# A change to a kernel

A Trainium2 kernel in Tile for eight cores. Each change is traced through the code before it is run; then its result is given, and at the end why.

## The inputs

From the reference program:

~~~python
D_MODEL = 2048
BATCH = 1
SEQ = 256
DEPTH = 2
HEAD_DIM = 128
N_Q_HEADS = 12
N_KV_HEADS = 4
GROUP = N_Q_HEADS // N_KV_HEADS
N_MEM_HEADS = 4
MEM_LEN = 256
WINDOW = 128
SW_BLOCK = 128
MOBA_BLOCK = 256
MOBA_TOPK = 3
MOBA_Q_CHUNK = 16
D_FF = 4 * D_MODEL
N_A_LAYERS = DEPTH // 2
N_B_LAYERS = DEPTH - N_A_LAYERS
ALPHA = (2 * DEPTH) ** 0.25
BETA = (8 * DEPTH) ** -0.25
LN_EPS = 1e-5
NEG_INF = -1e30
Q_W = N_Q_HEADS * HEAD_DIM
KV_W = N_KV_HEADS * HEAD_DIM
MQ_W = N_MEM_HEADS * HEAD_DIM
MIX_W = Q_W + MQ_W
IN_A_W = Q_W + 2 * KV_W + MQ_W
kernel_name = "yoco_swa_sink_moba_memory_deepnorm"
_drawn_inputs = setup_float32
def setup_float32(seed: int = 0) -> dict:
    key = jax.random.key(0)
    ks = jax.random.split(key, 12)
    nrm = jax.random.normal
    s = D_MODEL ** -0.5
    x = nrm(ks[0], (BATCH, SEQ, D_MODEL), jnp.float32)
    mem = nrm(ks[1], (BATCH, MEM_LEN, D_MODEL), jnp.float32)
    col_a = jnp.concatenate([jnp.ones((Q_W + KV_W,)), jnp.full((KV_W,), BETA),
                             jnp.ones((MQ_W,))]).astype(jnp.float32)
    w_in_a = nrm(ks[2], (N_A_LAYERS, D_MODEL, IN_A_W), jnp.float32) * s * col_a
    sinks_a = nrm(ks[3], (N_A_LAYERS, N_Q_HEADS), jnp.float32) * 0.5
    w_q_b = nrm(ks[4], (N_B_LAYERS, D_MODEL, MIX_W), jnp.float32) * s
    col_kv = jnp.concatenate([jnp.ones((KV_W,)), jnp.full((KV_W,), BETA)]).astype(jnp.float32)
    w_kv_shared = nrm(ks[5], (D_MODEL, 2 * KV_W), jnp.float32) * s * col_kv
    col_m = jnp.concatenate([jnp.ones((MQ_W,)), jnp.full((MQ_W,), BETA)]).astype(jnp.float32)
    w_mem_kv = nrm(ks[6], (DEPTH, D_MODEL, 2 * MQ_W), jnp.float32) * s * col_m
    w_o = nrm(ks[7], (DEPTH, MIX_W, D_MODEL), jnp.float32) * (MIX_W ** -0.5) * BETA
    w_up = nrm(ks[8], (DEPTH, D_MODEL, D_FF), jnp.float32) * s
    w_down = nrm(ks[9], (DEPTH, D_FF, D_MODEL), jnp.float32) * (D_FF ** -0.5) * BETA
    ln_g = 1.0 + 0.02 * nrm(ks[10], (DEPTH, 2, D_MODEL), jnp.float32)
    ln_b = 0.02 * nrm(ks[11], (DEPTH, 2, D_MODEL), jnp.float32)
    return {"x": x, "mem": mem, "w_in_a": w_in_a, "sinks_a": sinks_a, "w_q_b": w_q_b,
            "w_kv_shared": w_kv_shared, "w_mem_kv": w_mem_kv, "w_o": w_o,
            "w_up": w_up, "w_down": w_down, "ln_g": ln_g, "ln_b": ln_b}
def setup_float32(seed=0):
    import zlib
    import numpy as np
    out = dict(_drawn_inputs(seed))
    spreads = {}
    factors = {'mem': 4.319, 'sinks_a': 8.0, 'w_mem_kv': 3.655}
    for name, (base, spread) in spreads.items():
        noise = np.random.default_rng([zlib.crc32(name.encode()), seed]).standard_normal(out[name].shape)
        drawn = base * np.exp(spread * noise) if base else spread * noise
        out[name] = __import__('jax').numpy.asarray(drawn.astype(out[name].dtype))
    for name, factor in factors.items():
        out[name] = (out[name] * factor).astype(out[name].dtype)
    return out
def setup_inputs():
    return {k: jnp.asarray(v).astype(jnp.bfloat16) for k, v in setup_float32(0).items()}
~~~

## The kernel

This version passes the check below.

~~~python
import numpy as np
import ml_dtypes
import concourse.bass as bass
from concourse import mybir
BF = mybir.dt.bfloat16
F32 = mybir.dt.float32
ALU = mybir.AluOpType
ACTF = mybir.ActivationFunctionType
ALPHA = 4.0 ** 0.25
EPS = 1e-5
SCALE = 128.0 ** -0.5
GROUPS = [list(range(8))]
DEPTH_Q = 3
KORD = list(range(0, 16, 2)) + list(range(1, 16, 2))
def input_shard_spec():
    c = ("core_a", "core_b", "hbm")
    return {
        "mem": (None, None, c),
        "w_up": (None, None, c),
        "w_down": (None, c, None),
    }
def _tables():
    slopes = (2.0 ** (-8.0 * np.arange(1, 13) / 12.0)).astype(np.float32)
    per = np.zeros((8, 128, 6), np.float32)
    sel = np.zeros((8, 13, 2), np.float32)
    for r in range(8):
        p, par = r // 2, r % 2
        ha = 3 * p + 2 * par
        pair = [slopes[ha], np.float32(0.0) if par else slopes[3 * p + 1]]
        for i in range(2):
            hi = pair[i].astype(ml_dtypes.bfloat16).astype(np.float32)
            per[r, :, 2 * i] = -hi
            per[r, :, 2 * i + 1] = -(pair[i] - hi)
        per[r, :, 4] = 1.0 - par
        per[r, :, 5] = par
        sel[r, ha, 0] = -1.0
        sel[r, 12 if par else 3 * p + 1, 1] = -1.0
    q = np.arange(128)[:, None]
    k = np.arange(128)[None, :]
    neg = -1e33
    cur = np.where(q >= k, -(q - k), neg).astype(np.float32)
    prev_w = np.where(k > q, -(q + 128 - k), neg).astype(np.float32)
    prev_c = (-(q + 128 - k)).astype(np.float32)
    d0 = np.concatenate([cur, np.full((128, 128), neg)], 1)
    dw = np.concatenate([prev_w, cur], 1)
    dc = np.concatenate([prev_c, cur], 1)
    ident = np.eye(128)
    gsel = np.zeros((128, 128))
    gsel[np.arange(128) // 16, np.arange(128)] = 1.0
    cb = np.concatenate([ident, gsel, d0, dw, dc], 1).astype(ml_dtypes.bfloat16)
    tok = np.arange(128) % 16
    bm = (tok[:, None] == tok[None, :]).astype(np.float32) / 2048.0
    return per, sel.astype(ml_dtypes.bfloat16), cb, bm
def kernel(tc, ins, outs):
    nc = tc.nc
    V, S, T, SP, G = nc.vector, nc.scalar, nc.tensor, nc.sync, nc.gpsimd
    per_np, sel_np, cb_np, bm_np = _tables()
    per_d = nc.inline_tensor(per_np, name="tab_per")
    sel_d = nc.inline_tensor(sel_np, name="tab_sel")
    cb_d = nc.inline_tensor(cb_np, name="tab_cb")
    bm_d = nc.inline_tensor(bm_np, name="tab_bm")
    pid = SP.partition_id()
    par = pid % 2
    pr = pid // 2
    prs = {"T": None, "S": None, "V": None}
    for e, eng in (("T", T), ("S", S), ("V", V)):
        prs[e] = eng.snap(eng.partition_id() // 2).with_bounds(min_val=0, max_val=3)
    ha = SP.snap(pid + pr + par).with_bounds(min_val=0, max_val=11)
    x = ins["x"]
    with (
        tc.sbuf_pool(name="w", bufs=1) as wp,
        tc.sbuf_pool(name="act", bufs=1) as ap,
        tc.sbuf_pool(name="wk", bufs=2) as wk,
        tc.psum_pool(name="ps", bufs=1) as ps,
    ):
        paced = []
        def dma(out, in_, cost=1):
            ins_ = SP.dma_start(out=out, in_=in_)
            paced.append(ins_)
            if len(paced) > DEPTH_Q:
                tc.add_manual_dep(
                    ins_.ins,
                    paced[-1 - DEPTH_Q].ins.name,
                    mybir.DependencyInfo(mybir.DependencyClass.Sync, mybir.DependencyReason.DATA),
                    reason="bound the queue ahead of exchanges",
                )
            return ins_
        def load(shape, dt, src, name, pool=ap):
            t = pool.tile(shape, dt, name=name)
            SP.dma_start(out=t[:], in_=src)
            return t
        memn = ap.tile([128, 2, 256], BF, name="memn")
        ident_t = ap.tile([128, 128], BF, name="ident")
        ident = ident_t[:]
        xn = [wk.tile([128, 2048], BF, name="y") for b in range(2)]
        def load_x(eng, b):
            for c in range(2):
                eng.dma_start(
                    out=xn[b][:, 1024 * c : 1024 * c + 1024],
                    in_=x[0, 128 * b : 128 * b + 128, 1024 * c : 1024 * c + 1024],
                )
        S.dma_start(out=ident, in_=cb_d[:, 0:128])
        S.dma_start(out=memn[:], in_=ins["mem"][0].rearrange("(h t) c -> t h c", t=128))
        load_x(S, 0)
        S.preload_act_table_set("natural_log_exp_and_others")
        def load_cols(tile_ap, src2d, off):
            for k in range(2):
                dma(
                    tile_ap[:, 8 * k : 8 * k + 8, :],
                    src2d[1024 * k : 1024 * k + 1024, bass.ds(off, 128)].rearrange("(k j) c -> j k c", j=128),
                )
        WA = ins["w_in_a"][0]
        QB = ins["w_q_b"][0]
        KVB = ins["w_kv_shared"]
        offb_a = SP.snap(128 * (3 * pr + 1) + par * (2560 - 128 - 256 * pr)).with_bounds(min_val=128, max_val=2944)
        offb_b = SP.snap(128 * (3 * pr + 1) + par * (1536 - 128 - 256 * pr)).with_bounds(min_val=128, max_val=1920)
        kvo = SP.snap(128 * pr + 512 * par).with_bounds(min_val=0, max_val=896)
        mo = SP.snap(128 * pr + 512 - 512 * par).with_bounds(min_val=0, max_val=896)
        wq, wkv, wm, wo = [], [], [], []
        wup, wdn = [], []
        def load_qkv(l):
            q_ = [wp.tile([128, 16, 128], BF, name=f"wq{l}{i}", tag=f"wq{i}") for i in range(2)]
            kv_ = wp.tile([128, 16, 128], BF, name=f"wkv{l}", tag="wkv")
            qs, ob = (WA, offb_a) if l == 0 else (QB, offb_b)
            load_cols(kv_, WA if l == 0 else KVB, kvo + 1536 if l == 0 else kvo)
            load_cols(q_[0], qs, 128 * ha)
            load_cols(q_[1], qs, ob)
            wq.append(q_)
            wkv.append(kv_)
        def load_mem(l):
            m_ = wp.tile([128, 16, 128], BF, name=f"wm{l}", tag="wm")
            load_cols(m_, ins["w_mem_kv"][l], mo)
            wm.append(m_)
        def load_wo(l):
            o_ = [wp.tile([128, 2048], BF, name=f"wo{l}{i}", tag=f"wo{i}") for i in range(2)]
            for i, off in enumerate((128 * ha, offb_b)):
                for c in range(2):
                    cs = slice(1024 * c, 1024 * c + 1024)
                    dma(o_[i][:, cs], ins["w_o"][l][bass.ds(off, 128), cs])
            wo.append(o_)
        def load_up(l):
            u_ = []
            for c in range(4):
                halves = []
                for hf in range(2):
                    t = wp.tile([128, 8, 256], BF, name=f"wu{l}{c}{hf}", tag=f"wu{c}{hf}")
                    for k in range(2):
                        r0 = 1024 * hf + 512 * k
                        dma(
                            t[:, 4 * k : 4 * k + 4, :],
                            ins["w_up"][l, r0 : r0 + 512, 256 * c : 256 * c + 256].rearrange("(k j) c -> j k c", j=128),
                        )
                    halves.append(t)
                u_.append(halves)
            wup.append(u_)
        def load_down(l):
            d_ = []
            for n in range(4):
                halves = []
                for hf in range(2):
                    t = wp.tile([128, 4, 512], BF, name=f"wd{l}{n}{hf}", tag=f"wd{n}{hf}")
                    for k in range(2):
                        r0 = 512 * hf + 256 * k
                        dma(
                            t[:, 2 * k : 2 * k + 2, :],
                            ins["w_down"][l, r0 : r0 + 256, 512 * n : 512 * n + 512].rearrange(
                                "(k j) c -> j k c", j=128
                            ),
                        )
                    halves.append(t)
                d_.append(halves)
            wdn.append(d_)
        load_mem(0)
        load_x(SP, 1)
        load_qkv(0)
        per = load([128, 6], F32, per_d[bass.ds(pid, 1), :, :].rearrange("o p c -> (o p) c"), "per")
        sel = load([13, 2], BF, sel_d[bass.ds(pid, 1), :, :].rearrange("o p c -> (o p) c"), "sel")
        sk = ap.tile([13, 1], BF, name="sk")
        G.memset(sk[:], -1e30)
        SP.dma_start(out=sk[0:12, :], in_=ins["sinks_a"].rearrange("o h -> h o"))
        cb = load([128, 896], BF, cb_d[:, 128:1024], "cb")
        gsel = cb[:, 0:128]
        dtab = [cb[:, 128 + 256 * i : 384 + 256 * i] for i in range(3)]
        load_wo(0)
        xtok = x[0].rearrange("t (f n) -> t f n", n=256)
        hown = [
            load([128, 256], BF, xtok[bass.ds(16 * pid + 128 * b, 16), :, :].rearrange("t f n -> f t n"), f"hx{b}")
            for b in range(2)
        ]
        bm = load([128, 128], F32, bm_d[:, :], "bm")
        gb_in = ap.tile([8, 4, 2, 256], BF, name="gb_in")
        SP.dma_start(out=gb_in[:, :, 0, :], in_=ins["ln_g"].rearrange("l i (f n) -> f (l i) n", n=256))
        SP.dma_start(out=gb_in[:, :, 1, :], in_=ins["ln_b"].rearrange("l i (f n) -> f (l i) n", n=256))
        load_up(0)
        load_down(0)
        load_mem(1)
        load_qkv(1)
        load_wo(1)
        load_up(1)
        load_down(1)
        def bank(tag, n, shape, dt=F32):
            return ps.tile(shape, dt, tag=tag, name=tag, bufs=n)
        ev, od = per[:, 4:5], per[:, 5:6]
        recv = [[ap.tile([128, 8, 256], BF, name=f"recv{i}{b}")[:] for b in range(2)] for i in range(2)]
        gath1 = ap.tile([128, 2, 2048], BF, name="gath1")
        gath0 = ap.tile([128, 2, 2048], BF, name="gath0")
        gath = [[g_[:, b, :] for b in range(2)] for g_ in (gath0, gath1)]
        xt = gath1[:].rearrange("p b (k t) -> p (b k) t", t=256)
        memt = ap.tile([128, 8, 2, 256], BF, name="memt")
        memt_f = memt[:].rearrange("p r c t -> p r (c t)")
        rmv = ap.tile([128, 8, 256], BF, name="rmv")
        rkv = [ap.tile([128, 8, 128], BF, name=f"rkv{b}") for b in range(2)]
        bufs = recv[0] + recv[1] + [gath0[:], gath1[:], memt[:], rmv[:], rkv[0][:], rkv[1][:]]
        with tc.collective(replica_groups=GROUPS, shared_outs=bufs, sems=30) as cc:
            sems = list(cc.sems)
            def gather(dst, src):
                s = sems.pop(0)
                inc = cc.remote_dma_broadcast_einops(dst, src, remote_sem=s, repeat="R p e -> S p R e")
                cc.wait_inc(s, inc, acquire=[dst])
            def scatter_chunk(dst, y, n, s):
                return cc.remote_dma_broadcast_einops(
                    dst[32 * n : 32 * n + 32],
                    y[:, 512 * n : 512 * n + 512],
                    remote_sem=s,
                    rearrange="R (S t) (f n) -> S (f t) R n",
                    sizes=dict(t=16, f=2),
                )
            ev_t = {}
            clock = [0.0]
            def sig(name, delay=0.0):
                ev_t[name] = clock[0] + delay
            def run(streams):
                live = [[g, 0.0, None] for g in streams]
                while live:
                    pick_ = None
                    for st in live:
                        at = st[1]
                        if st[2] is not None:
                            if st[2] not in ev_t:
                                continue
                            at = max(at, ev_t[st[2]])
                        if pick_ is None or max(at, clock[0]) < pick_[1]:
                            pick_ = (st, max(at, clock[0]))
                    st, at = pick_
                    clock[0] = at
                    try:
                        cost, delay, wait = next(st[0])
                    except StopIteration:
                        live.remove(st)
                        continue
                    clock[0] += cost
                    st[1] = clock[0] + delay
                    st[2] = wait
            locked = [False]
            def take():
                while locked[0]:
                    yield go(0, 0.1)
                locked[0] = True
            def go(cost=0.0, delay=0.0, wait=None):
                return cost, delay, wait
            slo = ap.tile([128, 2, 2, 128], BF, name="slo")
            def slopes_in():
                for i in range(2):
                    for j in range(2):
                        V.tensor_scalar(slo[:, i, j, :], ident, per[:, 2 * i + j : 2 * i + j + 1], None, ALU.mult)
            def gains_in():
                for i in range(4):
                    pg = bank("m", 2, [128, 512])
                    T.matmul(
                        pg[:], lhsT=gsel[0:8, :], rhs=gb_in[:, i].rearrange("p a n -> p (a n)"), start=True, stop=True
                    )
                    S.copy(gb[:, i].rearrange("p a n -> p (a n)"), pg[:])
            gb = ap.tile([128, 4, 2, 256], BF, name="gb")
            mt = ap.tile([128, 2, 256], BF, name="mt")
            ktb = [ap.tile([128, 2, 128], F32, name=f"ktb{l}") for l in range(2)]
            vb = [ap.tile([128, 2, 128], BF, name=f"vb{l}") for l in range(2)]
            kta = [ap.tile([128, 2, 128], BF, name=f"kta{l}") for l in range(2)]
            va = [ap.tile([128, 2, 128], BF, name=f"va{l}") for l in range(2)]
            for l in range(2):
                G.memset(kta[l][:, 1, :], 0.0)
                G.memset(va[l][:, 1, :], 0.0)
            def x_transpose(b, q):
                pt = bank("acc", 2, [128, 4, 128], BF)
                for i in range(4):
                    kb = 4 * q + i
                    T.transpose(pt[:, i, :], xn[b][:, 128 * kb : 128 * kb + 128], ident)
                dst = xt[:, 4 * q : 4 * q + 4, 128 * b : 128 * b + 128]
                if q % 2:
                    S.copy(dst, pt[:])
                else:
                    V.tensor_copy(dst, pt[:])
            def mem_transpose():
                for c in range(2):
                    pt = bank("m", 2, [128, 2, 128], BF)
                    for h in range(2):
                        T.transpose(pt[:, h, :], memn[:, h, 128 * c : 128 * c + 128], ident)
                    S.copy(mt[:, c, :], pt[:].rearrange("p h t -> p (h t)"))
                gather(memt_f, mt[:].rearrange("p c t -> p (c t)"))
            def ht_view(ap_):
                v = ap_.rearrange("p (c r f t) -> p c f r t", c=2, f=8, r=8)
                return lambda kb: v[:, kb % 2, kb // 2]
            def pick(eng, t, i):
                return t[:, bass.ds(2 * prs[eng] + i, 1), :].rearrange("p o t -> p (o t)")
            def mem_kv(l):
                pk = bank("m", 2, [128, 512])
                for kb in KORD:
                    T.matmul(
                        pk[:, 0:256],
                        lhsT=wm[l][:, kb, :],
                        rhs=memt[:, kb // 2, kb % 2, :],
                        start=kb == KORD[0],
                        stop=kb == KORD[-1],
                    )
                    if kb in (6, 14, 7, 15):
                        yield go(0.5)
                mk = wk.tile([128, 256], BF, name="mk", bufs=1)
                S.copy(mk[:], pk[:, 0:256])
                gather(rmv[:], mk[:])
                V.tensor_scalar(ktb[l][:].rearrange("p h t -> p (h t)"), pk[:, 0:256], od, None, ALU.mult)
            def mem_v(l):
                pv = bank("m", 2, [128, 2, 128], BF)
                for h in range(2):
                    T.transpose(pv[:, h, :], pick("T", rmv, 0)[:, 128 * h : 128 * h + 128], ident)
                V.tensor_scalar(vb[l][:], pv[:], od, None, ALU.mult)
                sig(f"mem{l}", 0.5)
            def kv_proj(l, ht, n):
                pk = bank("m", 2, [128, 512])
                for kb in KORD:
                    T.matmul(pk[:, 0:n], lhsT=wkv[l][:, kb, :], rhs=ht(kb), start=kb == KORD[0], stop=kb == KORD[-1])
                kv = wk.tile([128, 256], BF, name="kv", bufs=1)
                S.copy(kv[:, 0:n], pk[:, 0:n])
                return kv
            def q_proj(l, ht, n, i):
                pq = bank("up", 2, [128, 512])
                for kb in KORD:
                    T.matmul(pq[:, 0:n], lhsT=wq[l][i][:, kb, :], rhs=ht(kb), start=kb == KORD[0], stop=kb == KORD[-1])
                q = wk.tile([128, 256], F32 if i else BF, name=f"q{i}")
                S.activation(q[:, 0:n], pq[:, 0:n], ACTF.Copy, scale=-SCALE)
                return q
            def kv_in(l, b):
                pv = bank("m", 2, [128, 128], BF)
                T.transpose(pv[:], pick("T", rkv[b], 1), ident)
                S.copy(kta[l][:, b, :], pick("S", rkv[b], 0))
                V.scalar_tensor_tensor(ktb[l][:, b, :], pick("V", rkv[b], 0), ev, ktb[l][:, b, :], ALU.mult, ALU.add)
                S.copy(va[l][:, b, :], pv[:])
                V.scalar_tensor_tensor(vb[l][:, b, :], pv[:], ev, vb[l][:, b, :], ALU.mult, ALU.add)
            def bias(l, b):
                tab = dtab[0] if b == 0 else dtab[1 + l]
                pls = []
                for i in range(2):
                    pl = bank("lg", 2, [128, 512])
                    for j in range(2):
                        T.matmul(pl[:, 0:256], lhsT=slo[:, i, j, :], rhs=tab, start=j == 0, stop=False)
                    if l == 0:
                        T.matmul(
                            pl[:, 256:257],
                            lhsT=sk[:].to_broadcast([13, 128]),
                            rhs=sel[:, i : i + 1],
                            start=False,
                            stop=False,
                        )
                    pls.append(pl)
                return pls
            def attn(l, b, qt, q0, pls):
                n = 257 if l == 0 else 256
                kt, vv = (kta[l], ktb[l]), (va[l], vb[l])
                nm = wk.tile([128, 2], F32, name="nm")
                den = wk.tile([128, 2], F32, name="den")
                pe = wk.tile([128, 2, 257], F32, name="pe")
                pn = wk.tile([128, 2, 256], BF, name="pn")
                for i in range(2):
                    T.matmul(
                        pls[i][:, 0:256],
                        lhsT=qt[i][:, q0 : q0 + 128],
                        rhs=kt[i][:].rearrange("p h t -> p (h t)"),
                        start=False,
                        stop=True,
                    )
                for i in range(2):
                    V.tensor_reduce(nm[:, i : i + 1], pls[i][:, 0:n], axis=mybir.AxisListType.X, op=ALU.min)
                    S.activation(
                        pe[:, i, 0:n],
                        pls[i][:, 0:n],
                        ACTF.Exp,
                        bias=nm[:, i : i + 1],
                        scale=-1.0,
                        accum_out=den[:, i : i + 1],
                    )
                for i in range(2):
                    V.reciprocal(den[:, i : i + 1], den[:, i : i + 1])
                    V.tensor_scalar(pn[:, i, :], pe[:, i, 0:256], den[:, i : i + 1], None, ALU.mult)
                yield go(0.9, 2.4)
                pt = bank("m", 2, [128, 4, 128], BF)
                pts = wk.tile([128, 4, 128], BF, name="pts")
                for i in range(2):
                    for h in range(2):
                        T.transpose(pt[:, 2 * i + h, :], pn[:, i, 128 * h : 128 * h + 128], ident)
                    if i:
                        V.tensor_copy(pts[:, 2:4, :], pt[:, 2:4, :])
                    else:
                        S.copy(pts[:, 0:2, :], pt[:, 0:2, :])
                yield go(0.3, 0.6)
                at = wk.tile([128, 2, 128], BF, name="at")
                po = bank("m", 2, [128, 2, 128])
                for i in range(2):
                    for h in range(2):
                        T.matmul(po[:, i, :], lhsT=vv[i][:, h, :], rhs=pts[:, 2 * i + h, :], start=h == 0, stop=h == 1)
                S.copy(at[:], po[:])
                yield go(0.3, 0.6)
                return at
            def rows_out(s, b, mm, cost):
                y = wk.tile([128, 2048], BF, name="y")
                rv = recv[s % 2][b]
                sem = sems.pop(0)
                inc = 0
                for n in range(4):
                    yp = bank("acc", 2, [128, 512])
                    mm(n, yp)
                    dst = y[:, 512 * n : 512 * n + 512]
                    if n % 2:
                        V.tensor_copy(dst, yp[:])
                    else:
                        S.copy(dst, yp[:])
                    inc += scatter_chunk(rv, y, n, sem)
                    yield go(cost)
                cc.wait_inc(sem, inc, acquire=[rv])
                sig(f"y{s}{b}")
            def out_proj(l, b, at):
                def mm(n, yp):
                    for i in range(2):
                        T.matmul(
                            yp[:],
                            lhsT=at[:, i, :],
                            rhs=wo[l][i][:, 512 * n : 512 * n + 512],
                            start=i == 0,
                            stop=i == 1,
                        )
                yield from rows_out(2 * l, b, mm, 0.52)
            def up(l, ht):
                ut = wk.tile([128, 8, 128], BF, name="ut")
                for g in range(2):
                    pu = bank("up", 2, [128, 4, 128])
                    for i in range(4):
                        m = 4 * g + i
                        for kb in KORD:
                            T.matmul(
                                pu[:, i, :],
                                lhsT=wup[l][m // 2][kb // 8][:, kb % 8, 128 * (m % 2) : 128 * (m % 2) + 128],
                                rhs=ht(kb),
                                start=kb == KORD[0],
                                stop=kb == KORD[-1],
                            )
                        if i < 3:
                            yield go(1.03)
                    r = wk.tile([128, 4, 128], F32, name="r")
                    S.activation(r[:, 0:2], pu[:, 0:2], ACTF.Relu)
                    S.activation(ut[:, 4 * g : 4 * g + 2, :], r[:, 0:2], ACTF.Square)
                    V.tensor_scalar(r[:, 2:4], pu[:, 2:4], 0.0, None, ALU.max)
                    V.tensor_tensor(ut[:, 4 * g + 2 : 4 * g + 4, :], r[:, 2:4], r[:, 2:4], ALU.mult)
                    yield go(1.03)
                return ut
            def down(l, b, ut):
                def mm(n, yp):
                    for k in range(8):
                        T.matmul(
                            yp[:],
                            lhsT=ut[:, k, :],
                            rhs=wdn[l][n][k // 4][:, k % 4, :],
                            start=k == 0,
                            stop=k == 7,
                        )
                yield from rows_out(2 * l + 1, b, mm, 2.1)
            def norm(s, b):
                rv = recv[s % 2][b]
                yield go(0, 2.0)
                t1 = wk.tile([128, 4, 256], BF, name="t1")
                V.tensor_tensor(t1[:], rv[:, 0:4, :], rv[:, 4:8, :], ALU.add)
                t2 = wk.tile([128, 2, 256], BF, name="t2")
                V.tensor_tensor(t2[:], t1[:, 0:2, :], t1[:, 2:4, :], ALU.add)
                t3 = wk.tile([128, 256], F32, name="t3")
                V.tensor_tensor(t3[:], t2[:, 0, :], t2[:, 1, :], ALU.add)
                z = wk.tile([128, 256], F32, name="z")
                st = wk.tile([128, 2], F32, name="st")
                V.scalar_tensor_tensor(z[:], hown[b][:], ALPHA, t3[:], ALU.mult, ALU.add, accum_out=st[:, 0:1])
                sq = wk.tile([128, 256], F32, name="sq")
                S.activation(sq[:], z[:], ACTF.Square, accum_out=st[:, 1:2])
                yield go(0, 2.6)
                yield from take()
                pst = bank("m", 2, [128, 512])
                T.matmul(pst[:, 0:2], lhsT=bm[:], rhs=st[:], start=True, stop=True)
                mv = wk.tile([128, 2], F32, name="mv")
                mean = wk.tile([128, 2], F32, name="mean")
                V.tensor_copy(mean[:], pst[:, 0:2])
                V.scalar_tensor_tensor(mv[:, 0:1], mean[:, 0:1], mean[:, 0:1], mean[:, 1:2], ALU.mult, ALU.subtract)
                V.tensor_scalar(mv[:, 0:1], mv[:, 0:1], 0.0, EPS, ALU.min, ALU.subtract)
                S.activation(mv[:, 1:2], mv[:, 0:1], ACTF.Ln, scale=-1.0)
                S.activation(mv[:, 1:2], mv[:, 1:2], ACTF.Exp, scale=-0.5)
                zg = wk.tile([128, 256], F32, name="zg")
                V.scalar_tensor_tensor(zg[:], z[:], mean[:, 0:1], gb[:, s, 0, :], ALU.subtract, ALU.mult)
                h = ap.tile([128, 256], BF, name=f"h{s}{b}", tag=f"h{b}")
                V.scalar_tensor_tensor(h[:], zg[:], mv[:, 1:2], gb[:, s, 1, :], ALU.mult, ALU.add)
                gt = gath[s % 2][b]
                if s == 3:
                    locked[0] = False
                    gv = gt.rearrange("p (r n) -> p r n", r=8)
                    gather(gv, h[:])
                    yield go(0, 2.0)
                    o_ = outs[0][0, 128 * b : 128 * b + 128, :].rearrange("(r t) (f n) -> f t r n", r=8, f=8)
                    for f in range(8):
                        (SP if f % 2 else S).dma_start(out=o_[f], in_=gv[16 * f : 16 * f + 16])
                    return None
                yield go(0, 2.2)
                hs = wk.tile([128, 2, 128], BF, name="hs")
                gc = gt.rearrange("p (c r n) -> p c r n", c=2, r=8)
                for c in range(2):
                    pt = bank("m", 2, [128, 128], BF)
                    T.transpose(pt[:], h[:, 128 * c : 128 * c + 128], ident)
                    if c:
                        V.tensor_copy(hs[:, c, :], pt[:])
                    else:
                        S.copy(hs[:, c, :], pt[:])
                    gather(gc[:, c], hs[:, c, :])
                locked[0] = False
                hf = ap.tile([128, 256], F32, name=f"hf{s}{b}", tag=f"hf{b}")
                V.scalar_tensor_tensor(hf[:], zg[:], mv[:, 1:2], gb[:, s, 1, :], ALU.mult, ALU.add)
                hown[b] = hf
                sig(f"h{s}{b}", 2.4)
                yield go(0.1, 2.4)
                return ht_view(gt)
            qt0, pls0 = [], []
            def start():
                yield go(0, 3.0)
                mem_transpose()
                for b in range(2):
                    for q in range(4):
                        x_transpose(b, q)
                yield go(3.0, 0)
                yield from mem_kv(0)
                xr = lambda kb: xt[:, kb, :]
                kv = kv_proj(0, xr, 256)
                for b in range(2):
                    gather(rkv[b][:], kv[:, 128 * b : 128 * b + 128])
                yield go(3.0)
                slopes_in()
                qt0.append(q_proj(0, xr, 256, 0))
                yield go(3.0)
                mem_v(0)
                qt0.append(q_proj(0, xr, 256, 1))
                pls0.append(bias(0, 0))
                for b in range(2):
                    kv_in(0, b)
                    sig(f"q{b}", 0.7)
                    yield go(0.2)
                yield go(0, 0, "y01")
                gains_in()
                yield go(1.0)
            def later_mem():
                yield go(0, 0, "y10")
                yield from mem_kv(1)
                yield go(0, 3.0)
                mem_v(1)
            def block(b):
                yield go(0, 0, f"q{b}")
                pls = pls0[0] if b == 0 else bias(0, b)
                at = yield from attn(0, b, qt0, 128 * b, pls)
                yield from out_proj(0, b, at)
                ht = yield from norm(0, b)
                ut = yield from up(0, ht)
                yield go(0, 0.9)
                yield from down(0, b, ut)
                ht = yield from norm(1, b)
                kv = kv_proj(1, ht, 128)
                gather(rkv[b][:], kv[:, 0:128])
                yield go(1.0)
                qt = []
                for i in range(2):
                    qt.append(q_proj(1, ht, 128, i))
                    yield go(1.0)
                pls = bias(1, b)
                yield go(0.5, 0.3, "mem1")
                kv_in(1, b)
                yield go(0.1, 0.7)
                at = yield from attn(1, b, qt, 0, pls)
                yield from out_proj(1, b, at)
                ht = yield from norm(2, b)
                ut = yield from up(1, ht)
                yield go(0, 0.9)
                yield from down(1, b, ut)
                yield from norm(3, b)
            E = mybir.EngineType
            with tc.manual_schedule(engines={E.PE, E.Pool}):
                run([start(), block(0), block(1), later_mem()])
~~~

## The check

Each version is built for the chip and then run in the instruction-level simulator with its race detector on. The run must end, and the outputs must be finite and agree with the reference within bounds. A version can fail by a data race, a semaphore race, a deadlock, NaN or inf, wrong values, a read of memory that it has not written, or a refusal by the build. The simulator fills memory that was never written with NaN and refuses most reads of bytes that still belong to an earlier tile. Tile gives a tile its slot at its first write; tiles of one tag take their slots in the order in which the code first writes them, while other ready work may be reordered; a deadlock over slots is found when the kernel is built.

## Change 1, to the kernel above

~~~diff
--- before.py
+++ after.py
@@ -230,34 +230,34 @@
             def sig(name, delay=0.0):
                 ev_t[name] = clock[0] + delay
             def run(streams):
-                live = [[g, 0.0, None] for g in streams]
+                live = [[g, 0.0, None, 0] for g in streams]
                 while live:
-                    pick_ = None
-                    for st in live:
+                    best = None
+                    for n, st in enumerate(live):
                         at = st[1]
                         if st[2] is not None:
                             if st[2] not in ev_t:
                                 continue
                             at = max(at, ev_t[st[2]])
-                        if pick_ is None or max(at, clock[0]) < pick_[1]:
-                            pick_ = (st, max(at, clock[0]))
-                    st, at = pick_
+                        key = (max(at, clock[0]), st[3], n)
+                        if best is None or key < best[0]:
+                            best = (key, st)
+                    (at, _, _), st = best
                     clock[0] = at
                     try:
-                        cost, delay, wait = next(st[0])
+                        cost, delay, wait, low = next(st[0])
                     except StopIteration:
                         live.remove(st)
                         continue
                     clock[0] += cost
-                    st[1] = clock[0] + delay
-                    st[2] = wait
-            locked = [False]
+                    st[1:] = [clock[0] + delay, wait, low]
+            locked, locked_a = [False], [False]
             def take():
                 while locked[0]:
                     yield go(0, 0.1)
                 locked[0] = True
-            def go(cost=0.0, delay=0.0, wait=None):
-                return cost, delay, wait
+            def go(cost=0.0, delay=0.0, wait=None, low=0):
+                return cost, delay, wait, low
             slo = ap.tile([128, 2, 2, 128], BF, name="slo")
             def slopes_in():
                 for i in range(2):
@@ -363,6 +363,11 @@
                 return pls
             def attn(l, b, qt, q0, pls):
                 n = 257 if l == 0 else 256
+                while locked_a[0]:
+                    yield go(0, 0.1)
+                locked_a[0] = True
+                if pls is None:
+                    pls = bias(l, b)
                 kt, vv = (kta[l], ktb[l]), (va[l], vb[l])
                 nm = wk.tile([128, 2], F32, name="nm")
                 den = wk.tile([128, 2], F32, name="den")
@@ -389,7 +394,8 @@
                 for i in range(2):
                     V.reciprocal(den[:, i : i + 1], den[:, i : i + 1])
                     V.tensor_scalar(pn[:, i, :], pe[:, i, 0:256], den[:, i : i + 1], None, ALU.mult)
-                yield go(0.9, 2.4)
+                yield go(1.1 if l == 0 else 0.7, 2.9)
+                locked_a[0] = False
                 pt = bank("m", 2, [128, 4, 128], BF)
                 pts = wk.tile([128, 4, 128], BF, name="pts")
                 for i in range(2):
@@ -399,16 +405,16 @@
                         V.tensor_copy(pts[:, 2:4, :], pt[:, 2:4, :])
                     else:
                         S.copy(pts[:, 0:2, :], pt[:, 0:2, :])
-                yield go(0.3, 0.6)
+                yield go(0.4, 0.7)
                 at = wk.tile([128, 2, 128], BF, name="at")
                 po = bank("m", 2, [128, 2, 128])
                 for i in range(2):
                     for h in range(2):
                         T.matmul(po[:, i, :], lhsT=vv[i][:, h, :], rhs=pts[:, 2 * i + h, :], start=h == 0, stop=h == 1)
                 S.copy(at[:], po[:])
-                yield go(0.3, 0.6)
+                yield go(0.4, 0.7)
                 return at
-            def rows_out(s, b, mm, cost):
+            def rows_out(s, b, mm, cost, low):
                 y = wk.tile([128, 2048], BF, name="y")
                 rv = recv[s % 2][b]
                 sem = sems.pop(0)
@@ -417,12 +423,12 @@
                     yp = bank("acc", 2, [128, 512])
                     mm(n, yp)
                     dst = y[:, 512 * n : 512 * n + 512]
-                    if n % 2:
+                    if n % 2 and not low:
                         V.tensor_copy(dst, yp[:])
                     else:
                         S.copy(dst, yp[:])
                     inc += scatter_chunk(rv, y, n, sem)
-                    yield go(cost)
+                    yield go(cost, 0, None, low)
                 cc.wait_inc(sem, inc, acquire=[rv])
                 sig(f"y{s}{b}")
             def out_proj(l, b, at):
@@ -435,7 +441,7 @@
                             start=i == 0,
                             stop=i == 1,
                         )
-                yield from rows_out(2 * l, b, mm, 0.52)
+                yield from rows_out(2 * l, b, mm, 0.6 if l else 0.95, 0)
             def up(l, ht):
                 ut = wk.tile([128, 8, 128], BF, name="ut")
                 for g in range(2):
@@ -451,13 +457,13 @@
                                 stop=kb == KORD[-1],
                             )
                         if i < 3:
-                            yield go(1.03)
+                            yield go(1.05, 0, None, 1)
                     r = wk.tile([128, 4, 128], F32, name="r")
-                    S.activation(r[:, 0:2], pu[:, 0:2], ACTF.Relu)
-                    S.activation(ut[:, 4 * g : 4 * g + 2, :], r[:, 0:2], ACTF.Square)
-                    V.tensor_scalar(r[:, 2:4], pu[:, 2:4], 0.0, None, ALU.max)
-                    V.tensor_tensor(ut[:, 4 * g + 2 : 4 * g + 4, :], r[:, 2:4], r[:, 2:4], ALU.mult)
-                    yield go(1.03)
+                    for c in range(2):
+                        S.activation(r[:, 2 * c : 2 * c + 2], pu[:, 2 * c : 2 * c + 2], ACTF.Relu)
+                    for c in range(2):
+                        S.activation(ut[:, 4 * g + 2 * c : 4 * g + 2 * c + 2, :], r[:, 2 * c : 2 * c + 2], ACTF.Square)
+                    yield go(1.05, 0, None, 1)
                 return ut
             def down(l, b, ut):
                 def mm(n, yp):
@@ -469,10 +475,11 @@
                             start=k == 0,
                             stop=k == 7,
                         )
-                yield from rows_out(2 * l + 1, b, mm, 2.1)
+                yield from rows_out(2 * l + 1, b, mm, 2.1, 1)
             def norm(s, b):
                 rv = recv[s % 2][b]
-                yield go(0, 2.0)
+                yield go(0, 2.3)
+                yield from take()
                 t1 = wk.tile([128, 4, 256], BF, name="t1")
                 V.tensor_tensor(t1[:], rv[:, 0:4, :], rv[:, 4:8, :], ALU.add)
                 t2 = wk.tile([128, 2, 256], BF, name="t2")
@@ -483,9 +490,8 @@
                 st = wk.tile([128, 2], F32, name="st")
                 V.scalar_tensor_tensor(z[:], hown[b][:], ALPHA, t3[:], ALU.mult, ALU.add, accum_out=st[:, 0:1])
                 sq = wk.tile([128, 256], F32, name="sq")
-                S.activation(sq[:], z[:], ACTF.Square, accum_out=st[:, 1:2])
-                yield go(0, 2.6)
-                yield from take()
+                V.scalar_tensor_tensor(sq[:], z[:], 1.0, z[:], ALU.mult, ALU.mult, accum_out=st[:, 1:2])
+                yield go(0, 2.7)
                 pst = bank("m", 2, [128, 512])
                 T.matmul(pst[:, 0:2], lhsT=bm[:], rhs=st[:], start=True, stop=True)
                 mv = wk.tile([128, 2], F32, name="mv")
@@ -509,23 +515,20 @@
                     for f in range(8):
                         (SP if f % 2 else S).dma_start(out=o_[f], in_=gv[16 * f : 16 * f + 16])
                     return None
-                yield go(0, 2.2)
+                yield go(0, 2.3)
                 hs = wk.tile([128, 2, 128], BF, name="hs")
                 gc = gt.rearrange("p (c r n) -> p c r n", c=2, r=8)
                 for c in range(2):
                     pt = bank("m", 2, [128, 128], BF)
                     T.transpose(pt[:], h[:, 128 * c : 128 * c + 128], ident)
-                    if c:
-                        V.tensor_copy(hs[:, c, :], pt[:])
-                    else:
-                        S.copy(hs[:, c, :], pt[:])
+                    V.tensor_copy(hs[:, c, :], pt[:])
                     gather(gc[:, c], hs[:, c, :])
                 locked[0] = False
                 hf = ap.tile([128, 256], F32, name=f"hf{s}{b}", tag=f"hf{b}")
                 V.scalar_tensor_tensor(hf[:], zg[:], mv[:, 1:2], gb[:, s, 1, :], ALU.mult, ALU.add)
                 hown[b] = hf
-                sig(f"h{s}{b}", 2.4)
-                yield go(0.1, 2.4)
+                sig(f"h{s}{b}", 2.6)
+                yield go(0.1, 2.6)
                 return ht_view(gt)
             qt0, pls0 = [], []
             def start():
@@ -534,22 +537,24 @@
                 for b in range(2):
                     for q in range(4):
                         x_transpose(b, q)
-                yield go(3.0, 0)
+                yield go(10.0, 0)
                 yield from mem_kv(0)
+                sig("mv0", 1.5)
                 xr = lambda kb: xt[:, kb, :]
                 kv = kv_proj(0, xr, 256)
                 for b in range(2):
                     gather(rkv[b][:], kv[:, 128 * b : 128 * b + 128])
-                yield go(3.0)
+                yield go(4.0)
                 slopes_in()
                 qt0.append(q_proj(0, xr, 256, 0))
-                yield go(3.0)
+                yield go(4.0)
                 mem_v(0)
                 qt0.append(q_proj(0, xr, 256, 1))
                 pls0.append(bias(0, 0))
+                yield go(3.0)
                 for b in range(2):
                     kv_in(0, b)
-                    sig(f"q{b}", 0.7)
+                    sig(f"q{b}", 1.0)
                     yield go(0.2)
                 yield go(0, 0, "y01")
                 gains_in()
@@ -561,12 +566,12 @@
                 mem_v(1)
             def block(b):
                 yield go(0, 0, f"q{b}")
-                pls = pls0[0] if b == 0 else bias(0, b)
+                pls = pls0[0] if b == 0 else None
                 at = yield from attn(0, b, qt0, 128 * b, pls)
                 yield from out_proj(0, b, at)
                 ht = yield from norm(0, b)
                 ut = yield from up(0, ht)
-                yield go(0, 0.9)
+                yield go(0, 1.0, None, 1)
                 yield from down(0, b, ut)
                 ht = yield from norm(1, b)
                 kv = kv_proj(1, ht, 128)
@@ -576,15 +581,15 @@
                 for i in range(2):
                     qt.append(q_proj(1, ht, 128, i))
                     yield go(1.0)
-                pls = bias(1, b)
-                yield go(0.5, 0.3, "mem1")
+                pls = None
+                yield go(0.0, 0.6, "mem1")
                 kv_in(1, b)
                 yield go(0.1, 0.7)
                 at = yield from attn(1, b, qt, 0, pls)
                 yield from out_proj(1, b, at)
                 ht = yield from norm(2, b)
                 ut = yield from up(1, ht)
-                yield go(0, 0.9)
+                yield go(0, 1.0, None, 1)
                 yield from down(1, b, ut)
                 yield from norm(3, b)
             E = mybir.EngineType
~~~

### Trace

1. The diff, hunk by hunk.
 - `run`/`go`: a fourth field `low`; the pick is now by `key = (max(at, clock[0]), st[3], n)`. New `locked_a`.
 - `attn`: polls `locked_a`, builds `pls` when None (tag "lg"), new costs, releases after the first yield.
 - `rows_out`: `low` selects S for the odd copies; out_proj cost becomes 0.95 (l=0) or 0.6.
 - `up`: Relu and Square all on S, tiles `r`, `ut`.
 - `norm`: `take()` moves ahead of `t1`; `sq` moves to V; `hs` copies both on V; delays 2.3, 2.7, 2.6.
 - `start`: costs raised; unused `sig("mv0")`; an extra `yield go(3.0)`.
 - `block`: `pls = None` for the later biases; delays.

2. Operands. `V.scalar_tensor_tensor(sq[:], z[:], 1.0, z[:], ...)` has fp32 SBUF inputs, both the same tile, so both start in the same quadrant, and it writes `st[:, 1:2]`, the column that S wrote before. The Relu on S reads PSUM `pu` and writes SBUF fp32 `r`; Square reads `r`, and its two halves cover elements 0:4 of `r` and 4g..4g+3 of `ut`. `V.tensor_copy(hs[:, c, :], pt[:])` has one PSUM input. Shapes are unchanged and no byte is left out.

3. Tuples: every yield goes through `go`, so the four-way unpack fits. `st[1:] = [clock[0] + delay, wait, low]` refills indices 1 to 3 of a four-element list. `n` in the key is unique, so no two keys are equal, and `st` is not in the key, so the comparison never reaches it.

4. Can a lock stay held for ever? `locked_a` is held across `yield go(1.1 if l == 0 else 0.7, 2.9)` alone, with no event. `locked` is held across `go(0, 2.7)` and `go(0, 2.3)`, again with no event, and is released for s == 3 before its gather. Both holders return by clock; the pollers advance by 0.1.

5. "lg" has 2 slots. `bias(0, 0)` takes both in `start`; `bias(0, 1)` is now traced inside `attn`, after block 0 traced its two Exp readers. Later pairs follow the same lock, so the PE order asks for a slot only after the previous pair's readers are traced. This closes.

6. Order now depends on the clock, because PE and Pool follow trace order and a read can only depend on a write traced before it. The event waits are q0, q1, y01, y10, mem1. One producer with no event towards its reader is `gains_in()`: it runs after `yield go(0, 0, "y01")` in `start` and holds the only writes of gb, `S.copy(gb[:, i]..., pg[:])`. Does norm(0, 0) still come after y01?

7. Run the clock, with 0 at `kv_in(0, 0)`.
 - 0: q0 is due at 1.0; clock 0.2; then q1 is due at 1.2; clock 0.4; `start` waits for y01.
 - 1.0: block 0 locks `locked_a`, traces logits; clock 2.1, next 5.0.
 - 2.1: block 1 finds the lock held and polls by 0.1 at no cost.
 - 5.0: block 0 releases, transposes; clock 5.4, next 6.1.
 - 5.4: block 1 locks, traces `bias(0, 1)` and logits; clock 6.5, next 9.4.
 - 6.5: block 0 traces PV; clock 6.9, next 7.6.
 - 7.6: block 0 out_proj n=0 ends 8.55, n=1 ends 9.5. Block 1 is due at 9.4, so its key is also 9.5, and the tie goes to the smaller `n`: live is [start, block 0, block 1, later_mem], so block 0 wins. n=2 ends 10.45, n=3 ends 11.4, and again block 0 wins: y00 signalled at 11.4, norm yields, next 13.7.
 - 11.4: block 1 releases, transposes; clock 11.8, next 12.5.
 - 12.5: block 1 PV; clock 12.9, next 13.6.
 - 13.6: block 1 out_proj n=0 ends 14.55.
 - 14.55: block 0 (due 13.7) ties, wins, takes `locked`, traces t1 to sq; next 14.55 + 2.7 = 17.25.
 - Block 1 n=1 ends 15.5, n=2 ends 16.45. Block 1 at 16.45 is before 17.25, so n=3 goes, ending 17.4.
 - 17.4: block 0 key (17.4, 0, 1), block 1 key (17.4, 0, 2). Block 0 is picked.

8. At that pick block 0 runs without a yield from `pst` through `zg` and `h`. Both read gb[:, 0]. Block 1 has not yet resumed to reach `cc.wait_inc(sem, inc, ...)` and `sig(f"y{s}{b}")`, so "y01" is not in `ev_t` and `start` has not run `gains_in`. The read of gb is traced with no write before it.

9. Does rounding move this? The polling adds no cost, and whether block 1 polls once more near 5.0 leaves its entry at 5.4. The tie at 17.4 is exact for block 1, whose `st[1]` is the clock itself, and block 0's 17.25 lies 0.15 below. `low` is 0 for both, since out_proj passes 0 and `go(0, 2.7)` in norm takes the default `low=0`. The order is fixed at trace time.

10. Could the old clock have had the same order? There block 1 entered attention at 1.6 without a lock. Block 0 ended out_proj at 7.88 and traced its sums at 10.34, next 12.94; block 1 signalled y01 at 10.86, and `gains_in` followed. The write came first with about 2 units to spare. The lock and the 0.95 cost take that margin away.

11. Can some other line order gb? `gb = ap.tile(...)` only names a tile; a slot comes at its first write. No memset writes it, and `gb_in` is a different tile. With the writer traced later, dependency tracking can only put the write after the read.

12. The rest: `ktb[l]` is written in `mem_kv` and added to in `kv_in` after `mem_v` (mem1 guards l=1), so its writers come first. `rows_out` on S for the odd `yp` leaves the scatter reading `y` after either copy. Neither fails.

13. Weighing: steps 7 and 8 give a read of gb ahead of any write, the same on every core and every schedule, met in the first norm. The NaN would be a consequence of that read, and a stop on a tile without written bytes comes earlier. The forecast is a read of unwritten memory; a builder refusal of the same read is the lesser alternative.

Verdict before the run: it reads memory that it has not written, or goes out of bounds (chance of passing: 4 in 100).

### Result

The version read memory that it had not written, or went out of bounds.

~~~text
concourse.bass_interp.WorkerFailure: Worker process crashed during simulation: 2 (exit code 1), 4 (exit code 1), 5 (exit code 1), 7 (exit code 1), 8 (exit code 1)
Worker 2 raised RuntimeError: Attempt to read data for sbuf tensor gb_289 (id: 73) accessed memory that's uninitialized
(The other workers' errors are in this exception's `raised`, and on stderr.)
~~~

## Trying a fix

Step 8 found this: worker 2's `gb_289` (id: 73) is the gb of `gains_in()`, read in norm(0, 0) at 17.4 with y01 unsent. Workers 4, 5, 7, 8 have no printed text. The writes must be traced first; waiting for y00 guarantees that and keeps the new clock.

~~~diff
--- before.py
+++ after.py
@@ -557,5 +557,5 @@
                     sig(f"q{b}", 1.0)
                     yield go(0.2)
-                yield go(0, 0, "y01")
+                yield go(0, 0, "y00")
                 gains_in()
                 yield go(1.0)
~~~

Block 0 sends y00 at 11.4 and then yields 2.3, so `start` wins the pick and traces all four writes of gb before either norm resumes. Every earlier tile of tag "m" has its readers traced by then, so the two slots suffice, and gb_in is loaded ahead of the reused weights. The later picks shift, but each lock still returns by clock. A second fault hidden behind the first read remains the main risk. Chance of passing: 88 in 100.

The patched version passed the check.

The run confirms that the trace now holds the writes of `gb` before their reads; the patched version was not run on a chip. It cures the fault and undoes no line of change 1. "keeps the new clock" is false: the 1.0 after `gains_in()` now falls at 11.4, so the picks after it move. For block 0 the order rests on the pick rule: after y00, `start` is due at once and wins every tie. For block 1's norm it relies on the clock, so "guarantees that" is too strong there. By the code, calling `gains_in()` before the q0 signal would mend it too (not run).

## Why change 1 failed

Deciding rule, from the code: the model clock in `run` fixes the trace order, and no event makes `norm` wait for `gains_in`. In the first kernel timing alone protected these lines: counted from `kv_in(0, 0)`, y01 came at 10.26 and the read at 12.86. A chip would be harmed too: by the code the read stands ahead of the only write, so the gains would be whatever the bytes held (not run).

The trace in hindsight. Steps 7 and 8 decided it, and their clock recounts as written: 5.4, 11.4, 14.55, 17.25 and 17.4. The figures of step 10 for the old clock are false after the 1.6, and so is its spare of about 2 units, though its conclusion holds. After 1.6 both blocks come due at 4.9, and step 10 gives that tie to block 0. In `run` the clock stands at 14.0 at `kv_in(0, 0)`, and in floating point block 0's 18.3 + 0.6 rounds to just above block 1's 16.5 + 2.4, so block 1 goes first. Block 0 then ends out_proj at 8.18, traces its sums at 10.26 and reads `gb` at 12.86; y01 comes at 10.26, a margin of 2.6. The forecast does not rest on these figures. The message settles the open alternative of step 13: the build accepted the program, and the simulator stopped on the uninitialized `gb`. It does not name the instruction, and it lists five workers, so "the same on every core" rests on the code, whose trace order does not depend on the core. The patched version passed with the lock and the 0.95 cost in place, so neither had to go.

To carry over. When a change adds a lock or alters costs in a trace-time scheduler, rerun its clock for every write that reaches its reader only by timing. Here, check that the stream holding the only writes of a tile is resumed before the first reader is traced.
